# A change to a kernel

A Trainium2 kernel in raw Bass. Each change is traced through the code before it is run; then its result is given, and at the end why.

## The inputs

From the reference program:

~~~python
D_MODEL = 1024
BATCH = 1
SEQ = 256
DEPTH = 2
GRID_W = 64
CTX_LEN = 256
D_MIX = D_MODEL
CONF_W = D_MIX // 4
SCONV_W = D_MIX // 4
LRU_W = D_MIX // 2
MIX_HEAD_DIM = 64
MIX_HEADS = D_MIX // MIX_HEAD_DIM
CONF_K = 31
SCONV_K = 3
LRU_CONV_K = 4
CONF_PAD = ((CONF_K - 1) // 2, (CONF_K - 1) // 2)
SCONV_PAD = ((SCONV_K - 1) // 2, (SCONV_K - 1) // 2)
LRU_PAD = (LRU_CONV_K // 2, LRU_CONV_K - 1 - LRU_CONV_K // 2)
LRU_HEAD_DIM = 64
LRU_HEADS = LRU_W // LRU_HEAD_DIM
LRU_C = 8.0
D_FF = ((8 * D_MODEL // 3 + 127) // 128) * 128
N_EXPERTS = 8
TOP_K = 2
N_DENSE = (DEPTH + 1) // 2
N_MOE = DEPTH // 2
EPS = 1e-6
SPLITS = (CONF_W, 2 * CONF_W, 2 * CONF_W + SCONV_W, 2 * CONF_W + 2 * SCONV_W,
          2 * CONF_W + 3 * SCONV_W, 2 * CONF_W + 3 * SCONV_W + LRU_W)
W_IN_COLS = 2 * CONF_W + 3 * SCONV_W + 2 * LRU_W
C_X_START = SPLITS[4]
C_X_END = SPLITS[5]
kernel_name = 'hybrid_conformer_shortconv_rglru_moe_dit'
~~~

The reference program's inputs, by name, type and shape:

~~~text
x: float32 [1, 256, 1024]
c: float32 [1, 1024]
ctx: float32 [1, 256, 1024]
c_ctx: float32 [1024]
w_mod: float32 [2, 1024, 6144]
b_mod: float32 [2, 6144]
g_norm1: float32 [2, 1024]
g_norm2: float32 [2, 1024]
w_in: float32 [2, 1024, 2304]
conf_w: float32 [2, 31, 256]
conf_b: float32 [2, 256]
conf_ln_g: float32 [2, 256]
conf_ln_b: float32 [2, 256]
sconv_w: float32 [2, 3, 256]
lru_conv_w: float32 [2, 4, 512]
lru_conv_b: float32 [2, 512]
lru_wa: float32 [2, 2, 8, 64, 64]
lru_ba: float32 [2, 2, 512]
lru_wx: float32 [2, 2, 8, 64, 64]
lru_bx: float32 [2, 2, 512]
lru_lam: float32 [2, 2, 512]
g_mix: float32 [2, 1024]
w_out: float32 [2, 1024, 1024]
ffn_w1: float32 [1, 1024, 2816]
ffn_w3: float32 [1, 1024, 2816]
ffn_w2: float32 [1, 2816, 1024]
router_w: float32 [1, 1024, 8]
router_b: float32 [1, 8]
moe_w1: float32 [1, 8, 1024, 2816]
moe_w3: float32 [1, 8, 1024, 2816]
moe_w2: float32 [1, 8, 2816, 1024]
g_final: float32 [1024]
~~~

## The kernel

This version passes the check below. Parts that the changes do not touch are left out, as marked.

~~~python
import concourse.bass as bass
from concourse import mybir
from contextlib import ExitStack
F32 = mybir.dt.float32
F32R = mybir.dt.float32r
I32 = mybir.dt.int32
U32 = mybir.dt.uint32
ALU = mybir.AluOpType
ACT = mybir.ActivationFunctionType
AXX = mybir.AxisListType.X
P = 128
D = 1024
KD = D // P
NC = 256
NX = 256
T = NC + NX
GRID = 64
ROWS = NX // GRID
DFF = 2816
KF = DFF // P
KG = KF // 2
# ... lines 22 to 41 left out
SPL = 3
WIN_ORDER = [0, 1, 4, 3, 2, 5, 6, 7, 8]
NWIN, NWOUT = 9, 4
UP, DOWN = 2 * KF // 2, KF // 2
PER_EXPERT = UP + DOWN
# ... lines 47 to 53 left out
E_SLOT = [j % RING for j in range(PER_EXPERT)]
# ... lines 55 to 117 left out
            self.marks[name] = self.n
        return 1
SPLIT = [("w_in", 0, c) for c in WIN_ORDER] + [("w_out", 0, c) for c in range(NWOUT)]
for _g in range(2):
# ... lines 122 to 128 stand in the diff
        return [(l, q, kq) for batch in MIX_MODS[c[1]] for l, q in batch for kq in range(MOD_K)]
    if c == ("w_out", 0, NWOUT - 1):
        return [(l, q, kq) for l, q in NORM_MODS for kq in range(MOD_K)]
    return []
# ... lines 133 to 143 left out
def program(nc, a, out, known, marks):
    def at(*name):
        return known[name] if known else 1
    ctx = ExitStack()
    with ctx:
# ... lines 149 to 158 left out
        ident = sb("ident", [P, P])
        ones_d = sb("ones_d", [P, 1])
        head_1 = sb("head_1", [P, HEADS - 2 + 32])
        eps = sb("eps", [P, 1])
# ... lines 163 to 166 left out
        modT = sb("modT", [P, 2, 48, 2])
        gs_s = nc.alloc_sbuf_tensor_at("gs_s", [P, 512], F32, offset=cursor[0])
        mrow = sb("mrow", [P, 2, 256])
        amp = sb("amp", [P, 2, 2, KD, 2])
        clp = sb("clp", [P, 16])
        cln = sb("cln", [P, 16])
        xT = sb("xT", [P, KD, T])
# ... lines 174 to 179 left out
        tb = sb("tb", [P, 2, T])
        sq = sb("sq", [P, 2, T])
        hid_s = nc.alloc_sbuf_tensor_at("hid_s", [P, 512], F32, offset=cursor[0])
        lt = nc.alloc_sbuf_tensor_at("lt", [P, 4, 16], F32, offset=cursor[0])
        rs = sb("rs", [P, T])
        area = cursor[0]
        h_hi = sb("h_hi", [P, KD, T], F32R)
        h_lo = sb("h_lo", [P, KD, T], F32R)
# ... lines 188 to 204 left out
        f_hi = sb("f_hi", [P, KG, T], F32R)
        f_lo = sb("f_lo", [P, KG, T], F32R)
# ... lines 207 to 262 left out
        before = sb("before", [P, P])
# ... lines 264 to 290 left out
        bank = [ctx.enter_context(nc.psum_tensor(f"bank{i}", [P, 512], F32)) for i in range(8)]
        MOD, STAT = bank[6], bank[7]
        pe_done, act_done, dve_done, pool_done = sem("pe_done"), sem("act_done"), sem("dve_done"), sem("pool_done")
# ... lines 294 to 316 left out
        def tok(s):
            return slice(s * NC, (s + 1) * NC)
        def quarter(ts, g):
            n = (ts.stop - ts.start) // GROUPS
            return slice(ts.start + n * g, ts.start + n * g + n), slice(0, n)
# ... lines 322 to 346 left out
        pe_n, act_n, dve_n, pool_n = (Count(marks) for _ in range(4))
# ... lines 348 to 365 left out
        def evacuated(c):
            if c[0] == "w_in" and c[2] != 3:
                return act_done, at("evac", ORD[c])
            if c[0] == "w_in":
                return dve_done, at("evac", ORD[c])
            if c[0] == "w_out":
# ... lines 372 to 377 stand in the diff
        def hds(u, n=1):
            if n == 1:
                return xT[:, u // 2, P * (u % 2):P * (u % 2) + P]
            return xT[:, u // 2:(u + n) // 2, 0:NC]
        def selTs(g=None):
            return xT[:, KD - 2 + g, 0:NC] if g is not None else xT[:, KD - 2:KD, 0:NC]
        def y_low(i8, l, ts, dve, V):
            dve.wait_ge(act_done, at("y_hi", l, i8))
            V.scalar_tensor_tensor(h_lo[:, i8, ts], y[:, i8, ts], colv("g_mix", 8 * l + i8),
                                   h_hi[:, i8, ts].bitcast(F32), ALU.mult, ALU.subtract)\
                .then_inc(dve_done, dve_n("y_lo", l, i8))
        block = ctx.enter_context(nc.Block())
        @block.sync
        def _(sp):
# ... lines 392 to 441 left out
            last = {E_SLOT[j]: j for j in range(PER_EXPERT)}
            def taken(j, shift):
# ... lines 444 to 510 left out
            def own():
                if pool_n.n:
                    pool.wait_ge(pool_done, pool_n.n)
# ... lines 514 to 601 left out
        def _(pe):
            def mm(dst, lhsT, rhs, first, last):
                return nc.tensor.matmul(dst, lhsT, rhs, start=first, stop=last)
            def split_mm(dst, w, x, first, last):
                mm(dst, w[0], x[0], first, False)
                mm(dst, w[0], x[1], False, False)
                return mm(dst, w[1], x[0], False, last)
# ... lines 609 to 616 left out
            for d in range(KD):
# ... lines 618 to 623 left out
                i.then_inc(pe_done, pe_n("xt", d))
            def columns(l, q):
# ... lines 626 to 631 left out
                i.then_inc(pe_done, pe_n("mod_col", l, q))
            def modulation(l, q, kqs=range(MOD_K)):
                rows = mod_rows(l, q)
                for kq in kqs:
# ... lines 636 to 643 left out
                    i.then_inc(pe_done, pe_n("used", *c))
            def mean_square(l, w, ts, blocks):
                for d in blocks:
                    pe.wait_ge(act_done, at("sq", l, w, d))
                    for g in range(GROUPS):
                        tokens, cols = quarter(ts, g)
                        i = mm(STAT[32 * g:32 * g + 32, cols], ones_d[:, :].to_broadcast([P, 32]), sq[:, d % 2, tokens], d == 0, d == KD - 1)
                    i.then_inc(pe_done, pe_n("ms", l, w, d))
            def broadcast(dst, ts, done, count, *name):
                for g in range(GROUPS):
                    tokens, cols = quarter(ts, g)
                    i = mm(dst[:, tokens], ident[:, 32 * g:32 * g + 1].to_broadcast([P, P]), rs[:, cols], True, True)
                i.then_inc(done, count(*name))
            def inverse_root(l, w, ts):
                pe.wait_ge(dve_done, at("r", l, w))
                broadcast(STAT, ts, pe_done, pe_n, "rs", l, w)
            def take(c):
                s = ORD[c]
                pe.wait_ge(dve_done, at("lo", s))
                if s >= 3:
                    pe.wait_ge(*evacuated(SPLIT[s - 3]))
                return (w_hi[:, s % SPL, :], w_lo[:, s % SPL, :]), bank[2 * (s % 3):2 * (s % 3) + 2]
            def project(c, ts, ready, ks=range(KD)):
                w, banks = take(c)
                for k in ks:
                    if ready:
                        pe.wait_ge(dve_done, at(*ready, k))
                    for t in range(2):
                        o = 256 * k + P * t
                        i = split_mm(banks[t][:, ts], (w[0][:, o:o + P], w[1][:, o:o + P]),
                                     (h_hi[:, k, ts], h_lo[:, k, ts]), k == 0, k == KD - 1)
                if ks[-1] == KD - 1:
                    i.then_inc(pe_done, pe_n("mm", ORD[c]))
            def product(l, n, t, k):
                c = ("w_in", l, WIN_ORDER[n])
                s = ORD[c]
                ts, o, sl = slice(lo[l], T), 256 * k + P * t, s % SPL
                i = split_mm(bank[2 * (s % 3) + t][:, ts], (w_hi[:, sl, o:o + P], w_lo[:, sl, o:o + P]),
# ... lines 682 to 687 stand in the diff
                for k in range(KD):
                    pe.wait_ge(dve_done, at("h_lo", l, 1, k))
                    product(l, 0, 0, k)
                    if l == 1 and k == 0:
                        take(("w_in", l, WIN_ORDER[1]))
                    if l == 0 and k == 1:
                        product(l, 0, 1, k)
                        take(("w_in", l, WIN_ORDER[1]))
                        product(l, 1, 0, 0)
                        product(l, 1, 0, 1)
                    elif l == 1 or k > 1:
                        product(l, 1, 0, k)
                        product(l, 0, 1, k)
                    else:
                        product(l, 0, 1, k)
                    if l == 1:
                        product(l, 1, 1, k)
                if l == 0:
                    pe.wait_ge(table_in, 16 * sum(len(parts) for parts, _, _ in TABLES[1:]))
                    pe.wait_ge(dve_done, at("t", 0, 1, KD - 1))
                    for m in range(1, len(TABLES)):
                        i = tables(m)
                    i.then_inc(pe_done, pe_n("tables"))
                    for k in range(KD):
                        product(l, 1, 1, k)
            def head_sums(l, ts, dst, blocks):
                for i8 in blocks:
                    pe.wait_ge(act_done, at("head_sq", l, i8))
                    for g in range(GROUPS):
                        tokens, cols = quarter(ts, g)
# ... lines 718 to 720 left out
                    i.then_inc(pe_done, pe_n("head_ms", l, i8))
            def head_factor(l, ts, i8):
                cols = head_cols(ts, i8 // 4)
                for g in range(GROUPS):
                    tokens, _ = quarter(ts, g)
                    for h in range(2):
                        c = 32 * g + 2 * i8 + h
                        i = mm(bank[HEAD_BANK[i8 % 4]][64 * h:64 * h + 64, tokens],
                               ident[:, c:c + 1].to_broadcast([P, 64]), rs[:, cols], True, True)
                i.then_inc(pe_done, pe_n("head_f", l, i8))
            for l in range(2):
                ts = slice(lo[l], T)
                if l == 0:
                    pe.wait_ge(act_done, at("cc"))
                    pe.wait_ge(dve_done, at("xT", "in", KD - 1))
                    pe.wait_ge(dve_done, at("PT_early"))
                    for kq in range(MOD_K):
                        mean_square(l, 1, slice(0, T), range(2 * kq, 2 * kq + 2))
                        modulation(*START_MODS[0], [kq])
                    inverse_root(l, 1, slice(0, T))
                    modulation(*START_MODS[1], range(2))
# ... lines 742 to 752 stand in the diff
                    d, t = q // 4, q % 4
                    if q < 4:
                        pe.wait_ge(dve_done, at("xc", l, t))
                    if q < 2:
                        pe.wait_ge(*evacuated(("w_in", l, WIN_ORDER[6 + q])))
# ... lines 758 to 761 left out
                    i.then_inc(pe_done, pe_n("gate", l, q))
# ... lines 763 to 766 left out
                    if q == MEAN_AT[l]:
                        pe.wait_ge(*evacuated(("w_in", l, WIN_ORDER[-1])))
# ... lines 769 to 771 left out
                        i.then_inc(pe_done, pe_n("conf_mean", l))
# ... lines 773 to 776 left out
                    if q == 4:
                        pe.wait_ge(dve_done, at("conf_c", l, 1))
                        for v in range(2):
                            pe.wait_ge(act_done, at("conf_sq", l, v))
                            for g in range(GROUPS):
                                tokens, cols = quarter(ts, g)
                                i = mm(STAT[32 * g:32 * g + 32, cols], ones_d[:, :].to_broadcast([P, 32]), sq[:, v, tokens],
                                       v == 0, v == 1)
                        i.then_inc(pe_done, pe_n("conf_var", l))
# ... lines 786 to 825 left out
                def up_block(c, w, banks, k):
# ... lines 827 to 830 left out
                    if k == KD - 1:
                        i.then_inc(pe_done, pe_n("mm", ORD[c]))
                for g in range(2):
                    for i11 in range(KG):
                        c = ("up", g, i11)
                        if (g, i11) == (0, 0):
                            pe.wait_ge(dve_done, at("h_lo", 0, 2, 0))
                            both = [("up", 0, n) for n in range(2)]
                            taken = [take(u) for u in both]
                            for k in range(KD):
                                pe.wait_ge(dve_done, at("h_lo", 0, 2, k))
                                for u, (w, banks) in zip(both, taken):
                                    up_block(u, w, banks, k)
                        elif (g, i11) != (0, 1):
                            w, banks = take(c)
                            for k in range(KD):
                                up_block(c, w, banks, k)
                        if (g, i11) == (0, 0):
                            pe.wait_ge(dve_done, at("t", 0, 2, KD - 1))
                            modulation(*NORM_MODS[1])
# ... lines 851 to 857 stand in the diff
                            if d == 0:
                                pe.wait_ge(dve_done, at("f_lo", g, k))
                            i = split_mm(banks[0][:, :], (w[0][:, P * k:P * k + P], w[1][:, P * k:P * k + P]),
                                         (f_hi[:, k, :], f_lo[:, k, :]), k == 0, k == KG - 1)
                        i.then_inc(pe_done, pe_n("mm", ORD[c]))
                        if g == 1 and d == 0:
# ... lines 864 to 869 stand in the diff
                pe.wait_ge(act_done, at("h", k))
                i = mm(bank[4][32 * g:32 * g + 32, 0:NX], rw[:, k, :], hT[:, k, :], k < GROUPS, k >= KD - GROUPS)
            i.then_inc(pe_done, pe_n("logit_rows"))
            def token_rows(t, half):
                for k in range(4 * half, 4 * half + 4):
                    i = nc.tensor.transpose(bank[2 * t + half][:, P * (k % 4):P * (k % 4) + P],
                                            hT[:, k, P * t:P * t + P], ident[:, :])
                i.then_inc(pe_done, pe_n("ht", t, half))
# ... lines 878 to 882 left out
            i.then_inc(pe_done, pe_n("logits"))
# ... lines 884 to 888 left out
            i.then_inc(pe_done, pe_n("total"))
# ... lines 890 to 893 left out
            i.then_inc(pe_done, pe_n("rank"))
            Kd, Ka = at("per_expert", "dve"), at("per_expert", "act")
            def gather(n, s):
                part, w = n // 4, gather_width(s)
# ... lines 898 to 902 left out
                i.then_inc(pe_done, pe_n("next_gather", n))
            def first_gather(part, b):
                src = (ht_hi, ht_lo)[part]
                for k in range(KD):
# ... lines 907 to 909 left out
                    if k % 2:
                        i.then_inc(pe_done, pe_n("first_gather", part, k // 2))
# ... lines 912 to 988 left out
            def s_mm(j, n, first):
                sd, sa = n * Ksd, n * Ksa
# ... lines 991 to 1020 left out
            def expert(turn_no, top=False, s=True):
                de, ae = turn_no * Kd, turn_no * Ka
                sd, sa = (turn_no * Ksd, turn_no * Ksa) if s else (0, 0)
# ... lines 1024 to 1056 left out
                def down(j):
# ... lines 1058 to 1063 left out
                    for kk in range(2):
                        k = 2 * (j - UP) + kk
                        for half in range(2):
                            cols = slice(D * kk + 512 * half, D * kk + 512 * half + 512)
# ... lines 1068 to 1168 left out
        def _(act):
            def hi(s):
                if s >= len(SPLIT):
                    return
                c = SPLIT[s]
                n = width(c)
                act.wait_ge(raw_in[POS[c] % RAW], arrived[c])
                if s >= SPL:
                    act.wait_ge(pe_done, at("mm", s - SPL))
                nc.scalar.activation(w_hi[:, s % SPL, 0:n], raw[:, POS[c] % RAW, 0:n], ACT.Copy)\
                    .then_inc(act_done, act_n("hi", s))
            def squares(l, w, ts, ready, blocks):
                for d in blocks:
                    act.wait_ge(dve_done, at("xT", *ready, d))
                    if d >= 2:
                        act.wait_ge(pe_done, at("ms", l, w, d - 2))
                    nc.scalar.activation(sq[:, d % 2, ts], xT[:, d, ts], ACT.Square)\
                        .then_inc(act_done, act_n("sq", l, w, d))
            def root(l, w, ts):
                act.wait_ge(pe_done, at("ms", l, w, KD - 1))
                _, cols = quarter(ts, 0)
                nc.scalar.activation(rs[:, cols], STAT[:, cols], ACT.Sqrt, bias=eps[:, :])\
                    .then_inc(act_done, act_n("sd", l, w))
            def h_high(l, w, which, dst, name):
                for d in range(KD):
                    act.wait_ge(dve_done, at("t", l, w, d))
                    for s in which:
                        shift = modT[:, l, 8 * (0 if w == 1 else 3) + d, s:s + 1]
                        ap = dst[:, d, tok(s)] if name == "h_hi" else dst[:, d, :]
                        i = nc.scalar.activation(ap, tb[:, d % 2, tok(s)], ACT.Identity, bias=shift)
                        if s != which[-1]:
                            i.then_inc(act_done, act_n())
                    i.then_inc(act_done, act_n(*((name, l, w, d) if name == "h_hi" else (name, d))))
                    if (l, w) == (0, 1) and d in (1, 4):
                        hi(1 + d // 4)
                    if d == 1 and (l, w) in NORM_SPLIT:
                        hi(NORM_SPLIT[l, w] + SPL)
# ... lines 1206 to 1216 left out
                i.then_inc(act_done, act_n(*(("cc",) if s else ())))
            def root_table(function=ACT.Sqrt):
                act.wait_ge(act_done, act_n.n)
                nc.scalar.activation(idle[:, :], eps[:, :], function).then_inc(act_done, act_n())
# ... lines 1221 to 1236 stand in the diff
                        act.wait_ge(dve_done, at("lam_abs"))
                        nc.scalar.activation(lt[:, 0, :], lt[:, 0, :], ACT.Exp, scale=-1.0)\
                            .then_inc(act_done, act_n("lam_exp"))
                    act.wait_ge(pe_done, at("mm" if t else "half", s1))
                    nc.scalar.activation(sq[:, t, ts], bank[2 * (s1 % 3) + t][:, ts], ACT.Tanh, scale=0.5)\
                        .then_inc(act_done, act_n("evac" if t else "evac_half", s1))
                hi(s1 + SPL)
                for c in WIN_ORDER[2:]:
                    s = ORD[("w_in", l, c)]
                    b = bank[2 * (s % 3):2 * (s % 3) + 2]
                    act.wait_ge(pe_done, at("mm", s))
                    hi(s + SPL)
                    for t in range(2):
                        last = ("evac", s) if t else ()
# ... lines 1251 to 1266 left out
                        i.then_inc(act_done, act_n(*last))
# ... lines 1268 to 1272 left out
                def gates(d, t):
# ... lines 1274 to 1277 left out
                    else:
                        act.wait_ge(pe_done, at("mm", ORD[("w_in", l, WIN_ORDER[-1])]))
                    b = bank[2 * (q % 2):2 * (q % 2) + 2]
                    nc.scalar.activation(lr[:, t, :], b[0][:, :], ACT.Tanh, scale=0.5,
                                         bias=colv("lru_ba", 8 * l + q)).then_inc(act_done, act_n())
                    nc.scalar.activation(li[:, t, :], b[1][:, :], ACT.Tanh, scale=0.5,
                                         bias=colv("lru_bx", 8 * l + q)).then_inc(act_done, act_n("gate_read", l, q))
                    act.wait_ge(act_done, act_n.n - 1)
                    k = 8 * l + q
                    nc.scalar.activation(la[:, t, :], lr[:, t, :], ACT.Exp, scale=cln[:, k:k + 1],
                                         bias=cln[:, k:k + 1]).then_inc(act_done, act_n())
                    nc.scalar.activation(lr[:, t, :], lr[:, t, :], ACT.Tanh, scale=clp[:, k:k + 1],
                                         bias=clp[:, k:k + 1]).then_inc(act_done, act_n("decay", l, q))
# ... lines 1291 to 1293 left out
                    nc.scalar.activation(lm[:, t, :], la[:, t, :], ACT.Square).then_inc(act_done, act_n("a2", l, q))
# ... lines 1295 to 1299 left out
                def head_root(part):
                    act.wait_ge(pe_done, at("head_ms", l, (1, KD - 1)[part]))
                    _, cols = quarter(ts, 0)
# ... lines 1303 to 1309 left out
                for d in range(2):
# ... lines 1311 to 1324 left out
                    if d == 0:
# ... lines 1326 to 1328 left out
                        _, cols = quarter(ts, 0)
# ... lines 1330 to 1332 left out
                for t in range(2):
                    act.wait_ge(dve_done, at("conf_n", l, t))
                    nc.scalar.activation(y[:, t, ts], y[:, t, ts], ACT.Silu, scale=colv("conf_ln_g", 2 * l + t),
                                         bias=colv("conf_ln_b", 2 * l + t)).then_inc(act_done, act_n("conf_y", l, t))
# ... lines 1337 to 1358 left out
                h_high(l, 2, (0, 1), h_hi, "h_hi")
                for g in range(2):
                    for i11 in range(KG):
                        s = ORD[("up", g, i11)]
# ... lines 1363 to 1365 left out
                        nc.scalar.activation(tb[:, i11 % 2, :], bank[2 * (s % 3)][:, :], ACT.Silu)\
                            .then_inc(act_done, act_n("silu", g, i11))
                        act.wait_ge(dve_done, at("hid", g, i11))
                        nc.scalar.activation(f_hi[:, i11, :], sq[:, i11 % 2, :], ACT.Copy)\
                            .then_inc(act_done, act_n("f_hi", g, i11))
# ... lines 1371 to 1383 stand in the diff
            nc.scalar.activation(pr[:, :, 1], pr[:, :, 0], ACT.Exp).then_inc(act_done, act_n("gap_exp"))
            for t in range(2):
                for half in range(2):
                    act.wait_ge(pe_done, at("ht", t, half))
# ... lines 1388 to 1412 left out
            def s_step(j, n):
                sp_, sd = n * at("per_s", "pe"), n * at("per_s", "dve")
                for g in parts_at(S_SILU_AT, j):
                    w = 512 if g < 2 else 384
                    act.wait_ge(s_pe, at("s_mm", S_DONE_AT[g]) + sp_)
                    if g:
                        act.wait_ge(s_dve, at("s_hid", g - 1) + sd)
# ... lines 1420 to 1430 left out
                if j == PER_EXPERT - 1:
                    act.wait_ge(s_pe, at("s_mm", j) + sp_)
                    act.wait_ge(s_dve, at("s_slot_w") + sd)
# ... lines 1434 to 1526 left out
        def _(dve):
            V = nc.vector
            def own(back=0):
                dve.wait_ge(dve_done, dve_n.n - back)
            def low(s):
                if s >= len(SPLIT):
                    return
                n = width(SPLIT[s])
                dve.wait_ge(act_done, at("hi", s))
                V.tensor_tensor(w_lo[:, s % SPL, 0:n], raw[:, POS[SPLIT[s]] % RAW, 0:n],
                                w_hi[:, s % SPL, 0:n].bitcast(F32), ALU.subtract).then_inc(dve_done, dve_n("lo", s))
            def inverse_rms(l, w):
                ts = slice(lo[l] if w == 2 else 0, T)
                dve.wait_ge(act_done, at("sd", l, w))
                _, cols = quarter(ts, 0)
                V.reciprocal(rs[:, cols], rs[:, cols]).then_inc(dve_done, dve_n("r", l, w))
            def normed(l, w, which, low_part):
                def t_of(d):
                    if d >= 2:
                        dve.wait_ge(act_done, at("h_hi", l, w, d - 2) if low_part else at("h", d - 2))
                        if low_part:
                            dve.wait_ge(dve_done, at("h_lo", l, w, d - 2))
                    for s in which:
                        i = V.scalar_tensor_tensor(tb[:, d % 2, tok(s)], xT[:, d, tok(s)], amp[:, l, w - 1, d, s:s + 1],
                                                   STAT[:, tok(s)], ALU.mult, ALU.mult)
                        i.then_inc(dve_done, dve_n(*(("t", l, w, d) if s == which[-1] else ())))
                def lo_of(d):
                    dve.wait_ge(act_done, at("h_hi", l, w, d))
                    for s in which:
                        shift = modT[:, l, 8 * (0 if w == 1 else 3) + d, s:s + 1]
                        i = V.scalar_tensor_tensor(h_lo[:, d, tok(s)], tb[:, d % 2, tok(s)], shift,
                                                   h_hi[:, d, tok(s)].bitcast(F32), ALU.add, ALU.subtract)
                        i.then_inc(dve_done, dve_n(*(("h_lo", l, w, d) if s == which[-1] else ())))
                own()
                dve.wait_ge(pe_done, at("rs", l, w))
                t_of(0)
                for d in range(KD):
                    if d + 1 < KD:
                        t_of(d + 1)
                    if (l, w, d) == (0, 1, 0):
                        low(0)
                    if low_part:
                        lo_of(d)
                    if (l, w) == (0, 1) and d in (1, 6):
                        low(1 + d // 6)
                    if d == 2 and (l, w) in NORM_SPLIT:
                        low(NORM_SPLIT[l, w] + SPL)
# ... lines 1574 to 1579 left out
            def modulated(l, q0, q1):
                dve.wait_ge(pe_done, at("mod_col", l, q1 - 1))
                for q in range(q0, q1):
                    v = MOD[:, 96 * l + 16 * q:96 * l + 16 * q + 16].rearrange("p (t g s) -> p g t s", t=2, s=2)
                    for s in range(2):
                        V.tensor_tensor(modT[:, l, 8 * q:8 * q + 8, s].rearrange("p (g t) -> p g t", t=2), v[:, :, :, s],
                                        colv("b_mod", 48 * l + 8 * q, 8).rearrange("p (g t) -> p g t", t=2), ALU.add)\
                            .then_inc(dve_done, dve_n())
            def amplitude(l, w):
                j = 8 * (1 if w == 1 else 4)
                own()
                for s in range(2):
                    V.scalar_tensor_tensor(amp[:, l, w - 1, :, s], modT[:, l, j:j + 8, s], 1.0,
                                           colv(f"g_norm{w}", 8 * l, 8), ALU.add, ALU.mult)\
                        .then_inc(dve_done, dve_n())
# ... lines 1595 to 1599 left out
            for d in range(KD):
                dve.wait_ge(pe_done, at("xt", d))
                V.tensor_copy(xT[:, d, :], bank[d % 6][:, :]).then_inc(dve_done, dve_n("xT", "in", d))
            def decay_rates():
                dve.wait_ge(act_done, at("lam_exp"))
                V.tensor_scalar(lt[:, 2, :], lt[:, 0, :], 2.0, None, ALU.add).then_inc(dve_done, dve_n())
                own()
                V.reciprocal(lt[:, 2, :], lt[:, 2, :]).then_inc(dve_done, dve_n())
# ... lines 1608 to 1612 left out
                V.tensor_scalar(lt[:, 3, :], lt[:, 2, :], 1.0 / 15, 1.0 / 13, ALU.mult, ALU.add).then_inc(dve_done, dve_n())
                for k in (11, 9, 7, 5, 3, 1):
# ... lines 1615 to 1617 left out
                    V.tensor_scalar(lt[:, 3, :], lt[:, 3, :], 1.0 / k, None, ALU.add).then_inc(dve_done, dve_n())
# ... lines 1619 to 1634 left out
                    V.tensor_scalar(colv(name, 0, n), colv(name, 0, n), 0.5, None, ALU.mult).then_inc(dve_done, dve_n())
            inverse_rms(0, 1)
            mod_row(*START_MODS[0])
            modulated(0, 0, 1)
# ... lines 1639 to 1652 stand in the diff
                        k = tapped[t]
                        if k == CONF_K:
                            return
                        w = colv("conf_w", 62 * l + 2 * k + t)
                        out_v = y[:, t, ts].rearrange("p (r w) -> p r w", w=GRID)
                        in_v = vp[:, t, conf_rows(l), k:k + GRID]
                        if k == 0:
                            i = V.tensor_scalar(out_v, in_v, w, colv("conf_b", 2 * l + t), ALU.mult, ALU.add)
                        else:
                            dve.wait_ge(dve_done, tapped["at", t])
                            i = V.scalar_tensor_tensor(out_v, in_v, w, out_v, ALU.mult, ALU.add)
# ... lines 1664 to 1666 left out
                def gated(t):
# ... lines 1668 to 1672 left out
                    if l == 0:
                        last = NC // GRID - 1
# ... lines 1675 to 1692 left out
                def head_inverse(part):
                    cols = head_cols(ts, part)
                    dve.wait_ge(act_done, at("head_sd", l, part))
                    V.reciprocal(rs[:, cols], rs[:, cols]).then_inc(dve_done, dve_n("head_r", l, part))
# ... lines 1697 to 1701 left out
                s0, s1 = ORD[("w_in", l, 0)], ORD[("w_in", l, 1)]
# ... lines 1703 to 1706 left out
                    halved()
                dve.wait_ge(pool_done, at("padded", l))
                dve.wait_ge(act_done, at("evac_half", s1))
                gated(0)
# ... lines 1711 to 1716 stand in the diff
                gated(1)
                tapped["gated"] = True
                dve.wait_ge(pe_done, at("mm", s1))
                low(s1 + SPL)
                conf_taps(budget[1])
                for c in WIN_ORDER[2:]:
                    s0 = ORD[("w_in", l, c)]
                    b = bank[2 * (s0 % 3):2 * (s0 % 3) + 2]
                    dve.wait_ge(pe_done, at("mm", s0))
                    low(s0 + SPL)
# ... lines 1727 to 1732 left out
                    elif c == 3:
                        dve.wait_ge(act_done, at("evac", ORD[("w_in", l, 4)]))
                        for t in range(2):
                            for s in st:
                                V.tensor_tensor(padded_s(t, s, 1), b[t][:, tok(s)], sx[:, t, tok(s)], ALU.mult)\
                                    .then_inc(dve_done, dve_n(*(("evac", s0) if (t, s) == (1, 1) else ())))
# ... lines 1739 to 1741 left out
                    elif c == 5:
# ... lines 1743 to 1754 left out
                        dve.wait_ge(act_done, at("evac", ORD[("w_in", l, 2)]))
# ... lines 1756 to 1758 left out
                        if l == 1:
                            dve.wait_ge(act_done, at("evac", s0))
                            lru_taps(range(2))
                    elif c == 6:
                        dve.wait_ge(act_done, at("evac", s0))
                        lru_taps(range(4) if l == 0 else range(2, 4))
                for d in range(2):
# ... lines 1766 to 1796 left out
                    for t in range(4):
# ... lines 1798 to 1800 left out
                        if d == 0:
                            V.tensor_tensor_scan(y[:, 4 + t, :], la[:, t, :], li[:, t, :], 0.0, ALU.mult, ALU.add)\
                                .then_inc(dve_done, dve_n("scan", l, 0, t))
                            if t == 2:
                                dve.wait_ge(act_done, at("conf_sd", l))
                                _, cols = quarter(ts, 0)
                                V.reciprocal(rs[:, cols], rs[:, cols]).then_inc(dve_done, dve_n("conf_r", l))
                            continue
                        for s in range(2):
                            V.tensor_tensor_scan(lr[:, t, tok(s)][:, ::-1], la[:, t, tok(s)][:, ::-1],
                                                 li[:, t, tok(s)][:, ::-1], lr[:, t, 0:1] if s else 0.0,
                                                 ALU.mult, ALU.add).then_inc(dve_done, dve_n())
# ... lines 1813 to 1818 left out
                        if t == 0:
                            dve.wait_ge(act_done, at("evac", ORD[("w_in", l, 8)]))
# ... lines 1821 to 1841 left out
                for c in range(NWOUT):
                    s0 = ORD[("w_out", l, c)]
                    dve.wait_ge(pe_done, at("mm", s0))
                    for t in range(2):
                        d = 2 * c + t
                        for s in st:
# ... lines 1848 to 1850 left out
                            i.then_inc(dve_done, dve_n(*(("xT", "w_out", l, d) if s == 1 else ())))
# ... lines 1852 to 1858 left out
                for g in range(2):
                    for i11 in range(KG):
                        s0 = ORD[("up", g, i11)]
                        dve.wait_ge(act_done, at("silu", g, i11))
                        if i11 >= 2:
                            dve.wait_ge(dve_done, at("f_lo", g, i11 - 2))
                        V.tensor_tensor(sq[:, i11 % 2, :], tb[:, i11 % 2, :], bank[2 * (s0 % 3) + 1][:, :], ALU.mult)\
                            .then_inc(dve_done, dve_n("hid", g, i11))
                        dve.wait_ge(act_done, at("f_hi", g, i11))
                        V.tensor_tensor(f_lo[:, i11, :], sq[:, i11 % 2, :], f_hi[:, i11, :].bitcast(F32),
                                        ALU.subtract).then_inc(dve_done, dve_n("f_lo", g, i11))
                        low(s0 + SPL)
# ... lines 1871 to 1887 stand in the diff
            V.tensor_scalar(rev[:, :], iota_e[:, :], -1.0, float(NE), ALU.mult, ALU.add).then_inc(dve_done, dve_n())
            dve.wait_ge(pe_done, at("logit_rows"))
            V.tensor_scalar(lgT[:, :], bank[4][:, 0:NX], rb[:, :], None, ALU.add).then_inc(dve_done, dve_n("logit_sum"))
            dve.wait_ge(pe_done, at("logits"))
            V.tensor_copy(lg[:, :, :], MOD[:, LOGIT:LOGIT + 2 * NE].rearrange("p (t e) -> p t e", t=2))\
# ... lines 1893 to 1899 left out
            V.tensor_tensor(pr[:, :, 0], top[:, :, 1], top[:, :, 0], ALU.subtract).then_inc(dve_done, dve_n("gap"))
# ... lines 1901 to 1908 left out
            V.tensor_tensor(mask[:, :, :], oh[:, 0, :, :], oh[:, 1, :, :], ALU.add).then_inc(dve_done, dve_n("mask"))
            dve.wait_ge(act_done, at("gap_exp"))
            V.tensor_scalar(pr[:, :, 2], pr[:, :, 1], 1.0, None, ALU.add).then_inc(dve_done, dve_n())
            own()
            V.reciprocal(pr[:, :, 2], pr[:, :, 2]).then_inc(dve_done, dve_n())
# ... lines 1914 to 1916 left out
            V.scalar_tensor_tensor(key[:, :], MOD[:, RANK + 2 * NE:RANK + 3 * NE], float(NE), rev[:, :],
                                   ALU.mult, ALU.add).then_inc(dve_done, dve_n())
# ... lines 1919 to 1931 left out
            V.scalar_tensor_tensor(pos[:, :, 0:NE], bank[7][:, RANK:RANK + 2 * NE].rearrange("p (t e) -> p t e", t=2), 1.0,
                                   mask[:, :, :], ALU.add, ALU.mult).then_inc(dve_done, dve_n())
            own()
            V.tensor_scalar(pos[:, :, 0:NE], pos[:, :, 0:NE], -1.0, None, ALU.add).then_inc(dve_done, dve_n())
# ... lines 1936 to 1970 left out
            def s_step(j, n):
                sp_, sa, sd = (n * at("per_s", x) for x in ("pe", "act", "dve"))
# ... lines 1973 to 2024 left out
            def expert(turn_no, top=False, s=True, last=False):
# ... lines 2026 to 2038 left out
                for j in range(PER_EXPERT):
                    n = j + SPL
                    dve.wait_ge(pe_done, at("e_mm", j) + pp)
                    if j == PER_EXPERT - 1:
                        for half in range(2):
                            cols = slice(512 * half, 512 * half + 512)
# ... lines 2045 to 2133 left out
            for t in range(2):
                for half in range(2):
                    cols = slice(512 * half, 512 * half + 512)
# ... lines 2137 to 2189 left out
            for t in range(2):
# ... lines 2191 to 2193 left out
                for half in range(2):
                    cols = slice(512 * half, 512 * half + 512)
# ... lines 2196 to 2219 left out
~~~

## The check

Each version is built for the chip and then run in the instruction-level simulator with its race detector on. The run must end, and the outputs must be finite and agree with the reference within bounds. A version can fail by a data race, a semaphore race, a deadlock, NaN or inf, wrong values, a read of memory that it has not written, or a refusal by the build. The simulator fills memory that was never written with NaN and refuses most reads of bytes that still belong to an earlier tile.

## Change 1, to the kernel above

~~~diff
--- before.py
+++ after.py
@@ -122,7 +122,7 @@
     SPLIT += [("up", _g, i) for i in range(KG)] + [("down", _g, d) for d in range(KD)]
 SPLIT += [("w_in", 1, c) for c in WIN_ORDER] + [("w_out", 1, c) for c in range(NWOUT)]
 ORD = {c: n for n, c in enumerate(SPLIT)}
-NORM_SPLIT = {(0, 2): ORD[("w_out", 0, NWOUT - 1)], (1, 1): ORD[("down", 1, KD - 1)]}
+NORM_SPLIT = {(0, 2): ORD[("w_out", 0, NWOUT - 1)]}
 LATE_SPLIT = set(NORM_SPLIT.values())
 def mods_after(c):
     if c[0] == "w_in" and c[2] == WIN_ORDER[-1]:
@@ -372,6 +372,8 @@
                 return dve_done, at("xT", "w_out", c[1], 2 * c[2] + 1)
             if c[0] == "up":
                 return dve_done, at("hid", c[1], c[2])
+            if c[1] == 1 and c[2] >= KD - 2:
+                return dve_done, at("xT", "down", 1, c[2], 0)
             return dve_done, at("xT", "down", c[1], c[2])
         def s_raw(j):
             return raw_x[:, :] if j % RING == RING - 1 else raw[:, RING + j % RING, :]
@@ -682,6 +684,52 @@
                              (h_hi[:, k, ts], h_lo[:, k, ts]), k == 0, k == KD - 1)
                 if k == KD - 1:
                     i.then_inc(pe_done, pe_n("mm" if t else "half", s))
+            def last_down():
+                two = [("down", 1, d) for d in (KD - 2, KD - 1)]
+                taken = [take(c) for c in two]
+                for s in (1, 0):
+                    for c, (w, banks) in zip(two, taken):
+                        for k in range(KG):
+                            i = split_mm(banks[0][:, tok(s)], (w[0][:, P * k:P * k + P], w[1][:, P * k:P * k + P]),
+                                         (f_hi[:, k, tok(s)], f_lo[:, k, tok(s)]), k == 0, k == KG - 1)
+                        i.then_inc(pe_done, pe_n("mm_x" if s else "mm", ORD[c]))
+                        if (s, c[2]) == (1, KD - 2):
+                            mean_square(1, 1, slice(0, T), [KD - 3])
+                        elif (s, c[2]) == (0, KD - 2):
+                            half_square(1, KD - 2)
+                            half_square(1, KD - 1)
+                half_root(1)
+            def half_square(s, d):
+                pe.wait_ge(act_done, at("sq", 1, 1, d, s))
+                for g in (2 * s, 2 * s + 1):
+                    tokens, cols = quarter(slice(0, T), g)
+                    i = mm(STAT[32 * g:32 * g + 32, cols], ones_d[:, :].to_broadcast([P, 32]), sq[:, d % 2, tokens],
+                           False, d == KD - 1)
+                i.then_inc(pe_done, pe_n("ms", 1, 1, d, s))
+            def half_root(s):
+                pe.wait_ge(dve_done, at("r", 1, 1, s))
+                for g in (2 * s, 2 * s + 1):
+                    tokens, cols = quarter(slice(0, T), g)
+                    i = mm(STAT[:, tokens], ident[:, 32 * g:32 * g + 1].to_broadcast([P, P]), rs[:, cols], True, True)
+                i.then_inc(pe_done, pe_n("rs", 1, 1, s))
+            def second_products():
+                for n in range(2):
+                    for k in range(4):
+                        pe.wait_ge(dve_done, at("h_lo", 1, 1, k, 1))
+                        if k == 0:
+                            take(("w_in", 1, WIN_ORDER[n]))
+                        for t in range(2):
+                            product(1, n, t, k)
+                for k in range(4, KD):
+                    pe.wait_ge(dve_done, at("h_lo", 1, 1, k, 1))
+                    for t in range(2):
+                        for n in range(2):
+                            product(1, n, t, k)
+                    if k == 4:
+                        for d in (KD - 2, KD - 1):
+                            half_square(0, d)
+                    if k == 6:
+                        half_root(0)
             def first_products(l):
                 pe.wait_ge(dve_done, at("h_lo", l, 1, 0))
                 take(("w_in", l, WIN_ORDER[0]))
@@ -742,11 +790,12 @@
                     columns(*START_MODS[0])
                     modulation(*START_MODS[1], range(2, MOD_K))
                     columns(*START_MODS[1])
+                    first_products(0)
                 else:
-                    mean_square(l, 1, slice(0, T), [KD - 1])
-                    inverse_root(l, 1, slice(0, T))
-                first_products(l)
+                    second_products()
                 for c in WIN_ORDER[2:]:
+                    if (l, c) == (1, 5):
+                        pe.wait_ge(dve_done, at("h_lo", 1, 1, KD - 1, 0))
                     project(("w_in", l, c), slice(0, T) if c in (5, 6) else ts, None)
                 pe.wait_ge(gate_in, 8 * 16 * (l + 1))
                 for q in range(8):
@@ -851,7 +900,7 @@
                         if (g, i11) == (0, 1):
                             for m in NORM_MODS:
                                 columns(*m)
-                    for d in range(KD):
+                    for d in range(KD if g == 0 else KD - 2):
                         c = ("down", g, d)
                         w, banks = take(c)
                         for k in range(KG):
@@ -864,6 +913,7 @@
                             pe.wait_ge(dve_done, at("t", 0, 2, KD - 1))
                         elif g == 1:
                             mean_square(1, 1, slice(0, T), [d - 1])
+                last_down()
             pe.wait_ge(rout_in, 32)
             for k in range(KD):
                 g = k % GROUPS
@@ -1221,16 +1271,53 @@
             root_table()
             for l in range(2):
                 ts = slice(lo[l], T)
-                squares(l, 1, slice(0, T), ("in",) if l == 0 else ("down", 1), range(KD) if l == 0 else [KD - 1])
-                root(l, 1, slice(0, T))
+                def half_square(s, d):
+                    act.wait_ge(dve_done, at("xT", "down", 1, d, s))
+                    act.wait_ge(pe_done, at("ms", 1, 1, d - 2))
+                    nc.scalar.activation(sq[:, d % 2, tok(s)], xT[:, d, tok(s)], ACT.Square)\
+                        .then_inc(act_done, act_n("sq", 1, 1, d, s))
+                def half_root(s):
+                    part = slice(64 * s, 64 * s + 64)
+                    act.wait_ge(pe_done, at("ms", 1, 1, KD - 1, s))
+                    if s == 0:
+                        act.wait_ge(pe_done, at("rs", 1, 1, 1))
+                    nc.scalar.activation(rs[part, 0:P], STAT[part, 0:P], ACT.Sqrt, bias=eps[part, :])\
+                        .then_inc(act_done, act_n("sd", 1, 1, s))
+                def half_high(s, d):
+                    act.wait_ge(dve_done, at("t", 1, 1, d, s))
+                    nc.scalar.activation(h_hi[:, d, tok(s)], tb[:, d % 2, tok(s)], ACT.Identity, bias=modT[:, 1, d, s:s + 1])\
+                        .then_inc(act_done, act_n("h_hi", 1, 1, d, s))
                 if l == 0:
+                    squares(l, 1, slice(0, T), ("in",), range(KD))
+                    root(l, 1, slice(0, T))
                     hi(0)
-                h_high(l, 1, (0, 1), h_hi, "h_hi")
+                    h_high(l, 1, (0, 1), h_hi, "h_hi")
+                else:
+                    for d in (KD - 2, KD - 1):
+                        half_square(1, d)
+                    half_root(1)
+                    for d in range(3):
+                        half_high(1, d)
+                    hi(ORD[("down", 1, KD - 2)] + SPL)
+                    half_square(0, KD - 2)
+                    for d in range(3, 5):
+                        half_high(1, d)
+                    half_square(0, KD - 1)
+                    for d in range(5, KD):
+                        half_high(1, d)
+                    act.wait_ge(pe_done, at("mm", ORD[("down", 1, KD - 1)]))
+                    hi(ORD[("down", 1, KD - 1)] + SPL)
+                    half_root(0)
+                    for d in range(4):
+                        half_high(0, d)
                 s0, s1 = ORD[("w_in", l, 0)], ORD[("w_in", l, 1)]
                 for t in range(2):
                     act.wait_ge(pe_done, at("mm" if t else "half", s0))
                     if t:
                         hi(s0 + SPL)
+                        if l == 1:
+                            for d in range(4, KD):
+                                half_high(0, d)
                     nc.scalar.activation(tb[:, t, ts], bank[2 * (s0 % 3) + t][:, ts], ACT.Copy)\
                         .then_inc(act_done, act_n(*(("evac", s0) if t else ())))
                     if l == t == 0:
@@ -1371,13 +1458,13 @@
                         hi(s + SPL)
                     if g == 1:
                         root_table()
-                    for d in range(KD):
+                    for d in range(KD if g == 0 else KD - 2):
                         if g == 1 and d:
                             squares(1, 1, slice(0, T), ("down", 1), [d - 1])
                         s = ORD[("down", g, d)]
                         act.wait_ge(pe_done, at("mm", s))
-                        if s not in LATE_SPLIT:
-                            hi(s + SPL)
+                        hi(s + SPL)
+                squares(1, 1, slice(0, T), ("down", 1), [KD - 3])
             h_high(1, 2, (1,), hT, "h")
             root_table(ACT.Exp)
             act.wait_ge(dve_done, at("gap"))
@@ -1639,14 +1726,56 @@
             mod_row(*START_MODS[1])
             modulated(0, 1, 2)
             amplitude(0, 1)
+            def down_add(g, d, s):
+                s0 = ORD[("down", g, d)]
+                name = ("xT", "down", g, d) if s == 1 else ()
+                if g == 1 and d >= KD - 2:
+                    dve.wait_ge(pe_done, at("mm_x" if s else "mm", s0))
+                    name = ("xT", "down", g, d, s)
+                V.scalar_tensor_tensor(xT[:, d, tok(s)], bank[2 * (s0 % 3)][:, tok(s)], modT[:, 0, 40 + d, s:s + 1],
+                                       xT[:, d, tok(s)], ALU.mult, ALU.add).then_inc(dve_done, dve_n(*name))
             for l in range(2):
                 ts = slice(lo[l], T)
                 st = streams[l]
+                if l == 0:
+                    normed(l, 1, (0, 1), True)
+                def half_inverse(s):
+                    part = slice(64 * s, 64 * s + 64)
+                    dve.wait_ge(act_done, at("sd", 1, 1, s))
+                    V.reciprocal(rs[part, 0:P], rs[part, 0:P]).then_inc(dve_done, dve_n("r", 1, 1, s))
+                def half_t(s, d):
+                    if d >= 2:
+                        dve.wait_ge(act_done, at("h_hi", 1, 1, d - 2, s))
+                        dve.wait_ge(dve_done, at("h_lo", 1, 1, d - 2, s))
+                    V.scalar_tensor_tensor(tb[:, d % 2, tok(s)], xT[:, d, tok(s)], amp[:, 1, 0, d, s:s + 1],
+                                           STAT[:, tok(s)], ALU.mult, ALU.mult).then_inc(dve_done, dve_n("t", 1, 1, d, s))
+                def half_low(s, d):
+                    dve.wait_ge(act_done, at("h_hi", 1, 1, d, s))
+                    V.scalar_tensor_tensor(h_lo[:, d, tok(s)], tb[:, d % 2, tok(s)], modT[:, 1, d, s:s + 1],
+                                           h_hi[:, d, tok(s)].bitcast(F32), ALU.add, ALU.subtract)\
+                        .then_inc(dve_done, dve_n("h_lo", 1, 1, d, s))
+                def half_normed(s, blocks, last=KD - 1):
+                    for d in blocks:
+                        if d == 0:
+                            half_t(s, 0)
+                        if d < last:
+                            half_t(s, d + 1)
+                        half_low(s, d)
                 if l == 1:
-                    inverse_rms(1, 1)
-                    modulated(1, 0, 2)
-                    amplitude(1, 1)
-                normed(l, 1, (0, 1), True)
+                    for d in (KD - 2, KD - 1):
+                        down_add(1, d, 1)
+                    half_inverse(1)
+                    dve.wait_ge(pe_done, at("rs", 1, 1, 1))
+                    half_normed(1, range(2))
+                    down_add(1, KD - 2, 0)
+                    half_normed(1, range(2, 4))
+                    low(ORD[("down", 1, KD - 2)] + SPL)
+                    down_add(1, KD - 1, 0)
+                    half_normed(1, range(4, KD))
+                    half_inverse(0)
+                    low(ORD[("down", 1, KD - 1)] + SPL)
+                    dve.wait_ge(pe_done, at("rs", 1, 1, 0))
+                    half_normed(0, range(4), 3)
                 def conf_taps(n):
                     for _ in range(n):
                         t = 1 if tapped[1] < tapped[0] and "gated" in tapped else 0
@@ -1711,6 +1840,9 @@
                 conf_taps(budget["half"])
                 dve.wait_ge(pe_done, at("mm", s0))
                 low(s0 + SPL)
+                if l == 1:
+                    half_t(0, 4)
+                    half_normed(0, range(4, KD))
                 if l == 0:
                     decay_rates()
                 dve.wait_ge(act_done, at("evac", s1))
@@ -1871,17 +2003,14 @@
                         if (g, i11) == (0, 0):
                             for m in NORM_MODS:
                                 mod_row(*m)
-                    for d in range(KD):
+                    for d in range(KD if g == 0 else KD - 2):
                         s0 = ORD[("down", g, d)]
                         dve.wait_ge(pe_done, at("mm", s0))
                         for s in range(2):
-                            i = V.scalar_tensor_tensor(xT[:, d, tok(s)], bank[2 * (s0 % 3)][:, tok(s)],
-                                                       modT[:, 0, 40 + d, s:s + 1], xT[:, d, tok(s)],
-                                                       ALU.mult, ALU.add)
-                            i.then_inc(dve_done, dve_n(*(("xT", "down", g, d) if s == 1 else ())))
-                        if s0 not in LATE_SPLIT:
-                            low(s0 + SPL)
-                own()
+                            down_add(g, d, s)
+                        low(s0 + SPL)
+                modulated(1, 0, 2)
+                amplitude(1, 1)
             inverse_rms(1, 2)
             normed(1, 2, (1,), False)
             dve.wait_ge(pool_done, at("routing"))
~~~

### Trace

1. The diff, in order.
- `NORM_SPLIT` drops the (1,1) entry.
- `evacuated` gives down(1,6) and down(1,7) the name `("xT","down",1,d,0)`.
- PE gains `last_down`, `half_square`, `half_root` and `second_products`. They touch the down banks, STAT (bank 7), `sq` and `rs`. A wait on `h_lo` is added before c=5.
- PE's down loop for g=1 stops at d=5.
- ACT gains half squares, roots and highs, with a new `hi` order.
- DVE gains `down_add`, half norms and new `low` places. `modulated` and `amplitude` move to the end of l=0.

2. Geometry. T=512 and GROUPS=4, so `quarter(slice(0,T), g)` gives 128 tokens and cols 0:128. Stream 1 is g=2,3, partitions 64:128 of STAT; stream 0 is g=0,1, partitions 0:64. `part = slice(64*s, 64*s+64)` matches.

3. Weight ring. Let down(1,6)=n, down(1,7)=n+1, w_in 0=n+2, w_in 1=n+3, w_in 4=n+4. Down 5 now always calls `hi(s + SPL)`, giving n+2. Then `hi(ORD[("down", 1, KD - 2)] + SPL)` gives n+3 and the next gives n+4. The DVE `low` calls give the same three in the same order. Nothing is lost or doubled.

4. Does the start of l=1 deadlock? PE: mm_x 6, mean square of 5, mm_x 7, mm 6, `half_square(1,6)`, `half_square(1,7)`, mm 7, `half_root(1)`. DVE's `down_add(1,d,1)` needs only mm_x. ACT's `half_square(1,6)` needs ms 4, and `half_square(1,7)` needs ms 5, issued earlier. ACT's root follows ms(7,1), DVE's reciprocal follows sd, and PE's broadcast follows r. ACT's `hi(n+3)` needs mm 6, already issued. The chain closes.

5. Second half. DVE's `down_add(1,6,0)` comes after norms 0 and 1, which need t and h_hi up to 1. ACT gives h_hi 0..2, then squares block 6. Then t3 and t4 come from DVE, and ACT gives h_hi 3,4 and squares block 7. PE at k=4 waits for h_lo 4 and both squares, all reachable. PE at k=6 waits r(0), which follows sd(0), which follows ms(7,0) from k=4. No cycle.

6. Can DVE wait for `evac_half` of s1 while ACT waits for t(0,4)? The statement with `("evac" if t else "evac_half", s1)` is inside `for t in range(2)`, so it completes in trip t=0. The added `half_high(0,4..7)` stands in trip t=1. DVE passes `gated(0)`, then mm s0 and `low`, then issues `half_t(0, 4)`. The suspicion of deadlock closes.

7. `half_normed(0, range(4), 3)` makes t0..t3 and low 0..3. Later `half_t(0,4)` and `half_normed(0, range(4,KD))` make t4..t7 and low 4..7. Every `h_lo` of stream 0 is written once, and PE waits for block 7 before c=5, the first full-width projection. Evacuations at l=1 use tok(1) of `tb` and `sq`, apart from tok(0).

8. `amp` and `modT` for l=1: is the lost `own()` covered? They are written before the last down adds. `half_t(1,0)` waits for PE's rs(1,1,1), which waited for the later DVE count r(1,1,1). Closed by that wait. In `half_root(1)`, rows 0:64 of `rs` hold finite values from layer 0 and meet zeros of `ident`, so no NaN enters.

9. Is the stream-0 sum kept in STAT until it is finished? `mean_square` starts with `d == 0`, so blocks 0..5 accumulate in STAT[0:64, 0:128]. Blocks 6 and 7 of stream 0 come later, with start `False`. Between them, PE's program order puts `half_root(1)`: `mm(STAT[:, tokens], ..., True, True)` with tokens 256:384 and 384:512, writing all 128 partitions.

10. The Trainium skill (PSUM) states that `first_mm` clears the written bits of the whole 2 KiB bank on every quadrant written, whichever columns it writes. Thus both broadcasts clear the bits of STAT[0:64, 0:128], although the data remains. They set bits only on columns 256:512. In `second_products` at k=4, `half_square(0, 6)` has start False and meets clear bits, so it overwrites. Block 7 then adds to block 6. The sum of blocks 0..5 is gone.

11. Stream 1 is safe: its half squares 6 and 7 both precede `half_root(1)`. Only the context tokens are hit. Their mean square keeps 2 of 8 blocks, roughly a quarter if blocks are alike, so 1/rms is about twice its due value. `half_t(0, d)` multiplies all eight blocks by it. The w_in chunks 5 and 6 are projected on all 512 tokens at l=1 and feed the recurrence. The scan runs from context into x, and the reverse scan of s=1 takes `lr[:, t, 0:1]`. The output tokens are therefore reached. All numbers stay finite.

12. Bank conflicts. `down_add(1,6,1)` reads tok(1) of block 6's bank after mm_x, while PE's later s=0 group writes tok(0) of that bank; no wait lies between them for block 6. For block 7, `half_square(1,7)` closes it. Also, PE's `half_square(0,·)` at k=4 writes STAT[0:64,0:128] with only h_lo 4 and the squares awaited, while `half_t(1,6)` and `half_t(1,7)` read STAT[:,256:512]. The bytes differ, yet the bank and quadrants are shared, and the skill's PSUM page makes a simultaneous access there an error. Whether they meet depends on timing: 33 matmuls of mm_x 7 separate the first pair, and 48 matmuls of k 0..3 delay PE in the second.

13. Weighing. The lost partial sum happens on every schedule, since it is fixed by PE's own order. The bank overlaps are possible rather than certain and would be reported as a race if met. The waits otherwise close. The forecast is finite but wrong values from the context normalisation of layer 1, with a bank conflict as the main alternative.

Verdict before the run: it gives wrong values (chance of passing: 12 in 100).

### Result

The version failed with a data race.

~~~text
PsumBankConflict: PSUM bank conflict (core 0): PE WRITE(bank2) and the earlier DVE READ(bank2) both use PSUM bank 2, partitions 0-31, and nothing orders them: the earlier instruction is DVE instruction #455 and engine PE is only synchronized with DVE instructions through #447.
Prior Instruction I-13341 : DVE TensorScalarPtr wait:S[pe_done]>=152 out=[dt.float32@xT_63_set+3328:[[4096, 128], [1, 256]]] in=[dt.float32@bank2_set+256:[[512, 128], [1, 256]], dt.float32@modT_57_set+93:[[192, 128], [1, 1]], dt.float32@xT_63_set+3328:[[4096, 128], [1, 256]]] op0=AluOpType.mult reverse0=False op1=AluOpType.add reverse1=False apply_transpose=False is_tensor_scalar_addr=False is_scalar_tensor_tensor=True is_tensor_tensor_scan=False negate_second_output=False  update:S[dve_done]++1
Current Instruction I-5338 :  PE Matmult out=[dt.float32@bank2_set:[[512, 128], [1, 256]]] in=[dt.float32r@f_hi_88_set:[[5632, 128], [1, 256]], dt.float32r@w_hi_65_set+2048:[[6144, 128], [1, 128]]] start_tensor_calc=True stop_tensor_calc=False tile_size=(128, 128) tile_position=(0, 0) 
~~~

## Trying a fix

Step 12 already found the reported pair: DVE #455 is `down_add(1, KD - 2, 1)` reading bank2 columns 256:512 after `mm_x`, and I-5338 is the stream-0 down matmul writing columns 0:256. `last_down` needs a wait on that add. Steps 12, 9 and 10 also name the STAT overlap and the lost sum, both mended here.

~~~diff
--- before.py
+++ after.py
@@ -690,4 +690,6 @@
                 for s in (1, 0):
                     for c, (w, banks) in zip(two, taken):
+                        if s == 0:
+                            pe.wait_ge(dve_done, at("xT", "down", 1, c[2], 1))
                         for k in range(KG):
                             i = split_mm(banks[0][:, tok(s)], (w[0][:, P * k:P * k + P], w[1][:, P * k:P * k + P]),
@@ -711,5 +713,5 @@
                 for g in (2 * s, 2 * s + 1):
                     tokens, cols = quarter(slice(0, T), g)
-                    i = mm(STAT[:, tokens], ident[:, 32 * g:32 * g + 1].to_broadcast([P, P]), rs[:, cols], True, True)
+                    i = mm(STAT[:, tokens], ident[:, 32 * g:32 * g + 1].to_broadcast([P, P]), rs[:, cols], s == 0, True)
                 i.then_inc(pe_done, pe_n("rs", 1, 1, s))
             def second_products():
@@ -726,8 +728,8 @@
                         for n in range(2):
                             product(1, n, t, k)
-                    if k == 4:
+                    if k == 6:
                         for d in (KD - 2, KD - 1):
                             half_square(0, d)
-                    if k == 6:
+                    if k == KD - 1:
                         half_root(0)
             def first_products(l):
~~~

The new wait needs only `mm_x`, so it cannot close a cycle. `h_lo` of block 6 follows `t` of block 7, so the squares at k == 6 meet no STAT reader. `mean_square` at d == 0 cleared the bits of columns 256:512, so the stream-1 broadcast with start False overwrites there and keeps the stream-0 sum. The risks are another user of STAT in a left-out line, a simulator rule on open groups, and an unseen alias of the context half. Chance of passing: 72 in 100.

The patched version stopped with an error in the simulator.

~~~text
RuntimeError: I-5414: start=False matmul into bank7 outside an open accumulation group in that PSUM bank (none started, already stopped, or the data belongs to another group): missing start=True?
~~~

### A second try, on top of the first

The bank2 conflict no longer shows, but the first patch fell short in `half_root(1)`. The message names a matmul into bank7 with start=False outside an open group. Counting from I-5338, past 33 matmuls of block 6, four of the half squares, 33 of block 7 and the waits, I-5414 is likely a broadcast of `half_root(1)`. Of the message's cases, "already stopped" is the likely one: for columns 256:512, `half_square(1, KD - 1)` stopped those of partitions 64:128, and the first of the two broadcasts itself has stop=True. With start=True in STAT the stream-0 bits would be cleared. So the stream-1 broadcast can open its own group in another bank. The odd bank of `("down", 1, KD - 1)`'s pair is written by no down chunk, and chunk 4 of w_in takes the pair only after `h_lo` 7.

~~~diff
--- before.py
+++ after.py
@@ -376,4 +376,6 @@
                 return dve_done, at("xT", "down", 1, c[2], 0)
             return dve_done, at("xT", "down", c[1], c[2])
+        def half_stat(s):
+            return bank[2 * (ORD[("down", 1, KD - 1)] % 3) + 1] if s else STAT
         def s_raw(j):
             return raw_x[:, :] if j % RING == RING - 1 else raw[:, RING + j % RING, :]
@@ -713,5 +715,5 @@
                 for g in (2 * s, 2 * s + 1):
                     tokens, cols = quarter(slice(0, T), g)
-                    i = mm(STAT[:, tokens], ident[:, 32 * g:32 * g + 1].to_broadcast([P, P]), rs[:, cols], s == 0, True)
+                    i = mm(half_stat(s)[:, tokens], ident[:, 32 * g:32 * g + 1].to_broadcast([P, P]), rs[:, cols], True, True)
                 i.then_inc(pe_done, pe_n("rs", 1, 1, s))
             def second_products():
@@ -1751,5 +1753,5 @@
                         dve.wait_ge(dve_done, at("h_lo", 1, 1, d - 2, s))
                     V.scalar_tensor_tensor(tb[:, d % 2, tok(s)], xT[:, d, tok(s)], amp[:, 1, 0, d, s:s + 1],
-                                           STAT[:, tok(s)], ALU.mult, ALU.mult).then_inc(dve_done, dve_n("t", 1, 1, d, s))
+                                           half_stat(s)[:, tok(s)], ALU.mult, ALU.mult).then_inc(dve_done, dve_n("t", 1, 1, d, s))
                 def half_low(s, d):
                     dve.wait_ge(act_done, at("h_hi", 1, 1, d, s))
~~~

STAT now keeps the stream-0 group open in partitions 0:64 until `half_square(0, KD - 1)` stops it, and both broadcasts start groups of their own. The odd bank's last `hid` reader was awaited when a down chunk took the pair, and all stream-1 `t` reads precede `h_lo` 7. No semaphore count changes. What remains is a left-out use of that bank or an alias behind `h_hi` that the earlier errors hid. Chance of passing: 77 in 100.

The patched version passed the check.

The patched version was not run on a chip. The wait orders block 6's stream-0 matmuls after its stream-1 add; the spare bank keeps the stream-0 group. Neither STAT hunk ran alone. With `half_stat(1)` off STAT, moving the squares and `half_root(0)` later is surplus order. One wait before the stream-0 loop would also serve. `half_square(1, KD - 1)` stopped columns 0:128, not 256:512 ("stopped those").

## Why change 1 failed

The rule comes from the message and the Trainium skill's PSUM page: two engines on one bank and quadrant must be ordered, even when their columns differ. The parent kernel filled a bank once per block; the `evacuated` wait in `take` guarded its reuse.

The first try's run shows a second rule, enforced by the simulator on matmuls issued as in this kernel: one with start=False must fall inside an open accumulation group in that PSUM bank. The PSUM page lets such a matmul overwrite where the bits are clear, so this refusal is the simulator's. A broadcast with start=True opens its own group, and while another group's sum is unfinished it must write a bank or quadrants where that sum does not lie, or wait until the sum has been finished, and also read where the broadcast overwrites it.

On a chip an actual overlap raises `PSUM_COLLISION` and can corrupt the read. Nothing orders the pair, so the hazard is real, though an overlap depends on timing (not run).

The trace in hindsight. Step 12 found the exact pair, "no wait lies between them for block 6", then discounted it because 33 matmuls intervene. It also left out the 4 matmuls of `mean_square` for block 5. Step 13 called the overlaps "possible rather than certain and would be reported as a race if met". The assumption was that accesses must coincide; a race detector objects to missing order whatever the distance. The printed order of `last_down` also puts this write before the lost STAT sum can matter, so the race is met first.

The lost sum in steps 9 to 11 agrees with the PSUM page, but its effect on the values was not run. The patched version avoids it by broadcasting stream 1 into another bank. That also removes step 12's second pair, `half_square(0, ...)` against `half_t(1, 6)` and `half_t(1, 7)`, which no wait in the failing version orders. No run reported that pair.

To carry over. When one PSUM bank's fill is split into column halves with separate evacuation, check that a wait orders each half's read against the other half's matmuls; neither disjoint columns nor intervening matmuls count as order. Rank an unordered pair that the run reaches as a certain report by the race detector, unless another fault is met first. Before a broadcast with start=True into a bank, check that no unfinished sum lies in the quadrants it writes.
